# A change to a kernel

A Trainium2 kernel in raw Bass. Each change is traced through the code before it is run; then its result is given, and at the end why.

## The inputs

From the reference program:

~~~python
D_MODEL = 1024
BATCH = 1
SEQ = 512
DEPTH = 1
GRID_W = 64
CTX_LEN = 256
SSD_HEADS = 8
SSD_HEAD_DIM = 64
SSD_INNER = SSD_HEADS * SSD_HEAD_DIM
SSD_STATE = 64
SSD_GROUPS = 2
SSD_CONV = 5
SSD_XBC = SSD_INNER + 2 * SSD_GROUPS * SSD_STATE
SSD_COLS = SSD_INNER + SSD_XBC + 2 * SSD_HEADS
HG_HEADS = 4
HG_DK = 128
HG_DV = 128
HG_INNER = HG_HEADS * HG_DV
HG_COLS = 5 * HG_INNER
D_MIX = SSD_INNER + HG_INNER
IN_COLS = SSD_COLS + HG_COLS
CHUNK = 64
N_EXPERTS = 32
TOP_K = 4
D_FF = D_MODEL
SWIGLU_ALPHA = 1.702
SWIGLU_LIMIT = 7.0
MOE_BLOCK = 128
EPS = 1e-6
kernel_name = 'hybrid_ssd_hgrn2_moe_diffusion_block'
_drawn_inputs = setup_inputs
def setup_inputs(seed: int = 0) -> dict:
    key = jax.random.key(seed)
    ks = jax.random.split(key, 26)
    f32 = jnp.float32
    nrm = lambda k, shape, s: jax.random.normal(k, shape, f32) * s
    dt0 = jnp.exp(jax.random.uniform(ks[10], (DEPTH, 2, SSD_HEADS), f32, math.log(1e-3), math.log(1e-1)))
    return {
        'x': nrm(ks[0], (BATCH, SEQ, D_MODEL), 1.0),
        'c': nrm(ks[1], (BATCH, D_MODEL), 1.0),
        'ctx': nrm(ks[2], (BATCH, CTX_LEN, D_MODEL), 1.0),
        'c_ctx': nrm(ks[3], (D_MODEL,), 1.0),
        'ada_w': nrm(ks[4], (DEPTH, D_MODEL, 6 * D_MODEL), 0.5 * D_MODEL ** -0.5),
        'ada_b': nrm(ks[5], (DEPTH, 6 * D_MODEL), 0.02),
        'mix_pre_norm': 1.0 + nrm(ks[6], (DEPTH, D_MODEL), 0.02),
        'mix_post_norm': 1.0 + nrm(ks[7], (DEPTH, D_MODEL), 0.02),
        'w_in': nrm(ks[8], (DEPTH, D_MODEL, IN_COLS), D_MODEL ** -0.5),
        'w_out': nrm(ks[9], (DEPTH, D_MIX, D_MODEL), D_MIX ** -0.5),
        'ssd_conv_w': nrm(ks[11], (DEPTH, SSD_CONV, SSD_XBC), SSD_CONV ** -0.5),
        'ssd_conv_b': nrm(ks[12], (DEPTH, SSD_XBC), 0.02),
        'ssd_dt_bias': dt0 + jnp.log(-jnp.expm1(-dt0)),
        'ssd_a_log': jnp.log(jax.random.uniform(ks[13], (DEPTH, 2, SSD_HEADS), f32, 1.0, 16.0)),
        'ssd_d': 1.0 + nrm(ks[14], (DEPTH, SSD_HEADS), 0.1),
        'ssd_norm': 1.0 + nrm(ks[15], (DEPTH, SSD_INNER), 0.02),
        'hg_lb': 1.0 + nrm(ks[16], (DEPTH + 1, 2, HG_INNER), 0.1),
        'hg_norm': 1.0 + nrm(ks[17], (DEPTH, HG_INNER), 0.02),
        'ffn_pre_norm': 1.0 + nrm(ks[18], (DEPTH, D_MODEL), 0.02),
        'ffn_post_norm': 1.0 + nrm(ks[19], (DEPTH, D_MODEL), 0.02),
        'router_w': nrm(ks[20], (DEPTH, D_MODEL, N_EXPERTS), D_MODEL ** -0.5),
        'router_b': nrm(ks[21], (DEPTH, N_EXPERTS), 0.01),
        'moe_w1': nrm(ks[22], (DEPTH, N_EXPERTS, D_MODEL, 2 * D_FF), D_MODEL ** -0.5),
        'moe_b1': nrm(ks[23], (DEPTH, N_EXPERTS, 2 * D_FF), 0.02),
        'moe_w2': nrm(ks[24], (DEPTH, N_EXPERTS, D_FF, D_MODEL), D_FF ** -0.5),
        'moe_b2': nrm(ks[25], (DEPTH, N_EXPERTS, D_MODEL), 0.02),
    }
def setup_inputs(seed=0):
    import zlib
    import numpy as np
    out = dict(_drawn_inputs(seed))
    spreads = {}
    factors = {'ctx': 5.511,
     'c_ctx': 6.275,
     'mix_pre_norm': 2.938,
     'mix_post_norm': 3.113,
     'ssd_conv_b': 3.393,
     'ssd_norm': 4.904,
     'hg_lb': 8.0,
     'hg_norm': 5.884,
     'ffn_post_norm': 25.707,
     'router_b': 4.283,
     'moe_b1': 8.0,
     'moe_b2': 8.0,
     'ssd_d': 2.751}
    for name, (base, spread) in spreads.items():
        noise = np.random.default_rng([zlib.crc32(name.encode()), seed]).standard_normal(out[name].shape)
        drawn = base * np.exp(spread * noise) if base else spread * noise
        out[name] = __import__('jax').numpy.asarray(drawn.astype(out[name].dtype))
    for name, factor in factors.items():
        out[name] = (out[name] * factor).astype(out[name].dtype)
    return out
~~~

## The kernel

This version passes the check below. Parts that the changes do not touch are left out, as marked.

~~~python
from contextlib import ExitStack
import numpy as np
import concourse.bass as bass
from concourse import mybir
F32 = mybir.dt.float32
BF16 = mybir.dt.bfloat16
F16 = mybir.dt.float16
U32 = mybir.dt.uint32
ALU = mybir.AluOpType
ACT = mybir.ActivationFunctionType
AX = mybir.AxisListType.X
P = 128
D = 1024
KD = D // P
SEQ, CTX = 512, 256
GRID_W = 64
ROWS = SEQ // GRID_W
NL, NCX = SEQ // P, CTX // P
NT = NL + NCX
# ... lines 20 to 25 left out
NE, TOPK, DFF = 32, 4, 1024
ALPHA, LIMIT = 1.702, 7.0
EPS = 1e-6
NONE = 4096.0
PAIRS = NE // 2
HEAVY, MID, LIGHT, SMALL = P, 3 * P // 4, P // 2, P // 4
N_HEAVY, N_SMALL = 6, 4
MOST = PAIRS + 21
NIT = MOST + 1
NCOL = 2 * NIT
# ... lines 36 to 38 left out
CW = CONV - 4
# ... lines 40 to 46 left out
ROOM = dict(zip(LOADS[4:], "BCAAACAB" + "AAADAAA" + "BAB"))
# ... lines 48 to 100 left out
    m.append(np.eye(P, dtype=bool))
# ... lines 102 to 134 left out
def program(nc, x, ctx_in, cols, rows, w_ada, w_in, w_out, w_rt, w1, w2, bb, cf_in, cu_in, rc_in, out):
    with ExitStack() as es:
        sems = {}
        def sem(n):
            if n not in sems:
                sems[n] = es.enter_context(nc.semaphore(n))
            return sems[n]
        def sb(n, shape, dt=F32):
            return es.enter_context(nc.sbuf_tensor(n, shape, dt))
        cf = sb("cf", [P, NCF])
        cu = sb("cu", [P, 7, P], U32)
        ident, le, ge, gt, lt, ones, iota = [cf[:, i * P:(i + 1) * P] for i in range(7)]
        colv = sb("colv", [P, NCC])
        rowv = sb("rowv", [P, NSM])
        row = {n: rowv[:, RR[n] - RR["snorm"]:RR[n] - RR["snorm"] + w] for n, w in
               (("snorm", 512), ("hnorm", 512), ("dtb", 16), ("alog", 16), ("dsk", 8), ("rb", 32))}
# ... lines 151 to 156 left out
        ss = sb("ss", [P, 3, 8])
# ... lines 158 to 171 left out
        def at(o, n, pat=None, **kw):
            v = arena[:, o:o + n]
            return v.rearrange(pat, **kw) if pat else v
        HT, W0, LA0, K0, CXR0 = take(KD * 768), take(8192), take(4096), take(4096), take(6 * CW)
# ... lines 176 to 179 left out
        W = {r: at(o, 4096, "p (k n) -> p k n", k=KD) for r, o in (("A", W0), ("B", W0 + 4096), ("C", S0), ("D", QV0))}
# ... lines 181 to 205 left out
        SS = at(K0 + 2048, 2048, "p (d c n) -> p d c n", d=2, c=NL)
# ... lines 207 to 222 left out
        ROOMS = [4096 * r for r in range(4)] + [16384, 20480, 32768, 36864, 24576, 28672]
        room = [at(o, 4096, "p (k n) -> p k n", k=4) for o in ROOMS]
        wr = [r[:, 2 * j:2 * j + 2, :] for r in room for j in range(2)]
        HALVES = (3, 9)
        M0 = 40960
        xg = at(M0, 1024)
        xgT = at(M0 + 1024, 1024, "p (k t) -> p k t", k=KD)
        xgTL = rowv[:, 0:512].rearrange("p (k t) -> p k t", k=KD)
        glu, lin, sg = [at(M0 + 2048 + 512 * j, 512) for j in range(3)]
        aT = at(M0 + 3584, 1024, "p (k t) -> p k t", k=KD)
        aTL = [at(M0 + o, 256, "p (k t) -> p k t", k=4) for o in (2048 + 256, 3072 + 256)]
        aTS = [at(M0 + o, 256, "p (k t) -> p k t", k=KD) for o in (2048 + 256,)][0]
        yv = at(M0 + 4608, 1024)
# ... lines 236 to 250 stand in the diff
            assert rpos[0] <= M0 + 5632
            return rpos[0] - n
        identb, leb, onesb = [at(rtake(P // 2), P // 2).bitcast(BF16) for _ in range(3)]
        M3b, KMb = [at(rtake(NL * NE // 2), NL * NE // 2).bitcast(BF16).rearrange("p (c e) -> p c e", c=NL) for _ in range(2)]
        rc = at(rtake(NRC), NRC)
        rcv = {n: rc[:, s] for n, s in RC.items()}
        kept = at(rtake(SEQ), SEQ)[0:NE]
        xrank, kmt = [at(rtake(SEQ // 2), SEQ // 2).bitcast(F16)[0:NE] for _ in range(2)]
# ... lines 259 to 267 left out
        Rk = cuf[:, 0:NL * NCOL].bitcast(F32).rearrange("p (c n) -> p c n", c=NL)
        KS = cuf[:, NL * NCOL:NL * NCOL + NL * NCOL // 2].bitcast(BF16).rearrange("p (c n) -> p c n", c=NL)
# ... lines 270 to 283 left out
        gate = sb("gate", [P, NL, TOPK])
        gsum = sb("gsum", [P, NL, 1])
        glast = sb("glast", [P, TOPK, NL])
# ... lines 287 to 290 left out
        ixM, spM = [sb(n, [P, w], U32) for n, w in (("ixM", 4), ("spM", 2))]
        ones3 = sb("ones3", [35, P], BF16)
        pall = es.enter_context(nc.psum_tensor("pall", [P, 8, 512], F32))
        ps = [pall[:, b, :] for b in range(8)]
        xn_d = nc.dram_tensor("xn_d", (SEQ, D), F32, kind="Internal").ap()
        x1_d = nc.dram_tensor("x1_d", (SEQ, D), F32, kind="Internal").ap()
        yp_d = nc.dram_tensor("yp_d", (SEQ * TOPK, D), F32, kind="Internal").ap()
        g_d = nc.dram_tensor("g_d", (1, D), F32, kind="Internal").ap()
# ... lines 299 to 308 left out
            def done(ins, s):
                ins.then_inc(sem(s), 1)
                n[s] = n.get(s, 0) + 1
                eng.wait_ge(sem(s), n[s])
# ... lines 313 to 319 left out
        def pair(i, base=0):
            return lambda a, b: a * i + (a * base + b)
# ... lines 322 to 325 left out
        def _(sp):
# ... lines 327 to 331 left out
            def load(i):
# ... lines 333 to 337 left out
                if name == "ada":
                    b, l = j // 4, j % 4
                    src = w_ada[256 * l:256 * l + 256, 2048 * b:2048 * b + 2048]
                    to = adaw[:, l] if b == 0 else Wk[ROOM[name, j]]
                elif name == "out":
                    src = w_out[j]
                    to = W[ROOM[name, j]]
                else:
                    o, n = COL[name]
                    src = w_in[:, KD * o:KD * (o + n)]
                    to = W[ROOM[name, j]][:, :, 0:n]
# ... lines 349 to 389 left out
            for j, o in enumerate((LA0, K0)):
                nc.sync.dma_start(at(o, 2048, "p (c n) -> p c n", c=2), x[256 * j:256 * j + 256, :].rearrange("(c p) n -> p c n", p=P))\
                  .then_inc(sem("res_in"), 16)
            def weights(r, e):
                return w1[e, r % 4] if r < 8 else w2[e, r - 8]
            def load_room(r, e):
                nc.sync.dma_start(room[r], weights(r, e).rearrange("a p (k n) -> p (a k) n", k=4)).then_inc(sem(f"room_in{r}"), 16)
            def load_half(r, j, e):
                nc.sync.dma_start(wr[2 * r + j], weights(r, e)[:, :, 2048 * j:2048 * j + 2048].rearrange("a p (k n) -> p (a k) n", k=2))\
                  .then_inc(sem(f"room_in{r}"), 16)
# ... lines 400 to 404 left out
            sp.wait_ge(sem("gates_ready"), 1)
            nc.sync.dma_start(g_d, gw[0:1, 1, :]).then_inc(sem("g_out"), 16)
# ... lines 407 to 409 left out
            sp.wait_ge(sem("bias_stored"), 48)
            load_bias_heavy(FIRST_E)
            for c in range(NL):
                sp.wait_ge(sem("x1_ready"), c + 1)
                nc.sync.dma_start(x1_d[c * P:(c + 1) * P, :], x1[c]).then_inc(sem("rows_out"), 16)
                sp.wait_ge(sem("xn_ready"), c + 1)
                nc.sync.dma_start(xn_d[c * P:(c + 1) * P, :], x1n[c]).then_inc(sem("rows_out"), 16)
                if c == 2:
                    sp.wait_ge(sem("unit_done"), len(UNITS))
# ... lines 419 to 423 left out
            sp.wait_ge(sem("rows_out"), 32 * NL)
            sp.wait_ge(sem("rows_summed"), NL + 1)
            for r, j in ((3, 1), (9, 1)):
                load_half(r, j, FIRST_E)
            sp.wait_ge(sem("routed"), 1)
            sp.wait_ge(sem("rows_out"), 32 * NL)
            last = sp.value_load(cnt_u[0:1, 1:2], min_val=PAIRS - 1, max_val=MOST - 1)
            def expert(n):
                return bass.ds(sp.value_load(eid[0:1, bass.ds(n, 1)], min_val=0, max_val=NE - 1), 1)
            def load_w1(kind, e, n):
                for r in range(4 * kind, 4 * kind + 4):
                    if n is not None:
                        sp.wait_ge(sem(("heavy_up", "light_up")[kind]), n(8, 2 * (r % 4) + 2))
                    load_room(r, e)
            def load_w2(e, n, o):
                for r in (8, 9):
                    sp.wait_ge(sem("down"), n(8, o + 2 * (r - 8) + 2))
                    load_room(r, e)
            def load_pair(n):
                el0, eh, el = [expert(n(2, j)) for j in (1, 2, 3)]
                load_w1(0, eh, n)
                sp.wait_ge(sem("bias_free"), n(2, 1))
                load_bias_heavy(eh)
                load_w2(el0, n, 0)
                load_w1(1, el, n)
                sp.wait_ge(sem("bias_free"), n(2, 2))
                load_bias_light(el)
                load_w2(eh, n, 4)
            el = expert(1)
            load_bias_light(el)
            load_w1(1, el, None)
# ... lines 455 to 473 stand in the diff
            mm = nc.tensor.matmul
            tp = nc.tensor.transpose
            def unit(u, part=None):
                name, j = u
# ... lines 478 to 489 left out
                elif name.startswith("out") and j:
                    pe.wait_ge(sem("r_sq"), NT + 2 * j - 1)
# ... lines 492 to 772 left out
                last.then_inc(sem("rows_summed"), 1)
# ... lines 774 to 806 left out
                    last.then_inc(sem("rows_summed"), 1)
# ... lines 808 to 821 left out
            last.then_inc(sem("route_step"), 1)
            for c in range(NL):
                last = mm(ps[1][0:NE, c * P:(c + 1) * P], M3b[:, c, :], identb, start=True, stop=True)
            last.then_inc(sem("route_step"), 1)
# ... lines 826 to 828 left out
            last.then_inc(sem("route_step"), 1)
            for c in range(NL):
                last = mm(ps[4][0:NE, c * P:(c + 1) * P], KMb[:, c, :], identb, start=True, stop=True)
            last.then_inc(sem("route_step"), 1)
# ... lines 833 to 841 left out
            def pick_first(b, h):
# ... lines 843 to 846 left out
                last.then_inc(sem("xg_turned"), 1)
            pe.wait_ge(sem("placed"), 1)
# ... lines 849 to 851 left out
            mm(ps[0][0:1, NE + 2:NE + 3], ovn, ones[0:NE, 0:1], start=True, stop=True).then_inc(sem("route_step"), 1)
# ... lines 853 to 860 left out
            mm(ps[0][0:1, 64:64 + NCOL], ecolh, pall_, start=True, stop=True).then_inc(sem("route_step"), 1)
            mids = pe.value_load(cnt_u[0:1, 0:1], min_val=PAIRS - N_HEAVY - 1, max_val=MOST - N_HEAVY - 1)
# ... lines 863 to 865 left out
            def landed(r, count):
                pe.wait_ge(sem(f"room_in{r}"), count + (16 if r in HALVES else 0))
            def up_heavy(hf, s):
# ... lines 869 to 873 left out
                last.then_inc(sem("heavy_up"), 1)
            def up_light(hf, s):
                for k2 in range(2):
                    for g in range(2):
                        k = 2 * s + k2
                        last = mm(ps[hf][64 * g:64 * g + 64], xgTL[:, k, :], wr[8 + 4 * hf + s][:, k2, g * 512:(g + 1) * 512],
                                  start=False, stop=k == KD - 1)
                last.then_inc(sem("light_up"), 1)
            def down_heavy(s):
                for k2 in range(2):
                    for n2 in range(2):
                        k = 2 * s + k2
# ... lines 886 to 896 stand in the diff
                for k2 in range(2):
                    for g in range(4):
                        k = 2 * s + k2
                        last = mm(ps[0][32 * g:32 * g + 32], xgTL[:, k, 0:SMALL],
                                  wr[8 + 4 * (g // 2) + s][:, k2, (g % 2) * 512:(g % 2 + 1) * 512], start=False, stop=k == KD - 1)
                last.then_inc(sem("light_up"), 1 if s < 3 else 5)
            def down_small(s):
                for k2 in range(2):
                    for g in range(4):
                        k = 2 * s + k2
                        last = mm(ps[4][32 * g:32 * g + 32, 0:256], aTS[:, k, :], wr[16 + s][:, k2, g * 256:(g + 1) * 256],
                                  start=False, stop=k == KD - 1)
                last.then_inc(sem("down"), 1)
# ... lines 910 to 930 left out
            def up_rest(s):
# ... lines 932 to 936 left out
                last.then_inc(sem("heavy_up"), 1 if s < 3 else 5)
# ... lines 938 to 945 left out
            def down_mid(s):
# ... lines 947 to 955 left out
                last.then_inc(sem("down"), 1)
            def do_heavy(n, small, mid_next, first):
# ... lines 958 to 977 left out
                pe.wait_ge(sem("y_ready"), n(2, 1))
                bias_heavy(4, 2048).then_inc(sem("bias_free"), 1)
                pe.wait_ge(sem("aT_ready"), n(4, 2))
# ... lines 981 to 984 left out
                pe.wait_ge(sem("aT_ready"), n(4, 3))
# ... lines 986 to 1004 left out
            def do_mid(n, more=True):
# ... lines 1006 to 1024 left out
                pe.wait_ge(sem("aT_ready"), n(4, 2))
                pe.wait_ge(sem("xgT_ready"), n(3, 3))
                bias_light(0, 0)
                for s in range(4):
                    if s % 2 == 0:
                        landed(4 + s // 2, n(16, 16))
                    up_light(0, s)
# ... lines 1032 to 1042 stand in the diff
                pe.wait_ge(sem("aT_ready"), n(4, 3))
                for s in range(4):
# ... lines 1045 to 1050 stand in the diff
                pe.wait_ge(sem("y_ready"), n(2, 2))
                bias_small(4, 2048, 256).then_inc(sem("bias_free"), 1)
                pe.wait_ge(sem("aT_ready"), n(4, 5))
                for s in range(4):
# ... lines 1055 to 1061 stand in the diff
                bias_light(1, 1024)
                for s in range(4):
                    if s % 2 == 0:
                        landed(6 + s // 2, n(16, 16))
# ... lines 1066 to 1081 stand in the diff
                if SMALLS[i]:
                    do_small(n, rselS if SMALLS[i + 1] else rselL)
                else:
                    do_light(n, True)
            with pe.Fori(0, mids) as i:
                n = pair(i, N_HEAVY)
                do_mid(n)
# ... lines 1089 to 1105 stand in the diff
            done = chained(act)
            act.wait_ge(sem("consts_in"), 32)
            act.wait_ge(sem("mod_ready"), 1)
            A(sc[:, :, 0:2], colv[:, CC["c"]].rearrange("p (k s) -> p k s", s=2), ACT.Silu).then_inc(sem("sc_ready"), 1)
# ... lines 1110 to 1152 left out
            def root_x(t):
                act.wait_ge(sem("r_ms"), t + 1)
                A(ss[:, 2, t:t + 1], ss[:, 1, t:t + 1], ACT.Sqrt).then_inc(sem("r_rt"), 1)
            def order_x(t):
                for h in range(2):
                    n, c = 2 * t + h, t - NCX
                    act.wait_ge(sem("h_read"), n + 1)
                    to = hT[:, 4 * h:4 * h + 4, CTX:CTX + SEQ].rearrange("p k (g r) -> p k r g", r=ROWS)
# ... lines 1161 to 1311 left out
                act.wait_ge(sem("r_ms"), NT + 2 * c + 1)
# ... lines 1313 to 1315 left out
                act.wait_ge(sem("r_ms"), NT + 2 * c + 2)
                A(ss[:, 2, c:c + 1], ss[:, 1, c:c + 1], ACT.Sqrt).then_inc(sem("r_rt"), 1)
            def keep_rows(c):
                if c:
                    act.wait_ge(sem("rows_summed"), c + 1)
                for h in range(2):
                    act.wait_ge(sem("hx_turned"), 2 * c + h + 1)
                    A(hxT[:, 4 * h:4 * h + 4, :].rearrange("p k t -> p (k t)"), ps[3 + 4 * h], ACT.Copy).then_inc(sem("hx_read"), 1)
# ... lines 1324 to 1342 left out
            act.wait_ge(sem("route_step"), 2)
            A(kept, ps[1][0:NE, :], ACT.Copy).then_inc(sem("route_kept"), 1)
            act.wait_ge(sem("route_step"), 4)
            A(kmt, ps[4][0:NE, :], ACT.Copy).then_inc(sem("route_kept"), 1)
            act.wait_ge(sem("top_sub"), 1)
            A(gate[:].rearrange("p c k -> p (c k)"), gate[:].rearrange("p c k -> p (c k)"), ACT.Exp).then_inc(sem("top_exp"), 1)
            act.sem_inc(sem("y_ready"), 1)
# ... lines 1350 to 1358 left out
            def gate_heavy(n):
                act.wait_ge(sem("glu_ready"), n)
                A(sg, glu, ACT.Sigmoid, scale=ALPHA).then_inc(sem("sg_ready"), 1)
            def gate_light(n, by=1):
                act.wait_ge(sem("glu_ready"), n)
                A(sg[:, 0:256], glu[:, 0:256], ACT.Sigmoid, scale=ALPHA).then_inc(sem("sg_ready"), by)
            for h in range(2):
                act.wait_ge(sem("xg_turned"), h + 1)
                spread_first(h, 3 - 2 * h)
            act.wait_ge(sem("routed"), 1)
            mids = act.value_load(cnt_u[0:1, 0:1], min_val=PAIRS - N_HEAVY - 1, max_val=MOST - N_HEAVY - 1)
            def see_light(n, small=False):
                act.wait_ge(sem("xg_turned"), n(3, 3))
                modulate(xgTL, SMALL if small else LIGHT, 1)
            def see_next(n, w):
                act.wait_ge(sem("xg_turned"), n(3, 5))
                modulate(xgT, w, 2)
            def keep_y(n, w=D):
                act.wait_ge(sem("down"), n(8, 4))
                act.wait_ge(sem("light_moved"), n(1, 1))
                A(yv[:, 0:w], pall[:, 4:6, :].rearrange("p b n -> p (b n)")[:, 0:w], ACT.Copy).then_inc(sem("y_ready"), 1)
            def do_light(n, more=True):
                gate_light(n(4, 4))
# ... lines 1382 to 1389 stand in the diff
                act.wait_ge(sem("down"), n(8, 8))
                act.wait_ge(sem("heavy_moved"), n(1, 2))
                A(yv[:, 0:256], ps[4][:, 0:256], ACT.Copy).then_inc(sem("y_ready"), 1)
            for i in range(N_HEAVY):
                n = pair(i)
# ... lines 1395 to 1404 left out
            with act.Fori(0, mids) as i:
# ... lines 1406 to 1412 left out
                do_light(n)
            n = pair(mids, N_HEAVY)
            gate_light(n(4, 1))
            see_light(n)
# ... lines 1417 to 1430 stand in the diff
        def _(v):
            tt, ts, stt, cp = nc.vector.tensor_tensor, nc.vector.tensor_scalar, nc.vector.scalar_tensor_tensor, nc.vector.tensor_copy
            done = chained(v)
            def mean(s, col, width, count):
                v.wait_ge(sem(f"{s}_sq"), count)
                done(ts(ss[:, 1, col], ss[:, 0, col], 1.0 / width, EPS, ALU.mult, ALU.add), f"{s}_ms")
                v.wait_ge(sem(f"{s}_rt"), count)
                done(nc.vector.reciprocal(ss[:, 1, col], ss[:, 2, col]), "v_chain")
# ... lines 1439 to 1443 left out
            def store_x(t):
                for h in range(2):
                    v.wait_ge(sem("x_turned"), 2 * t + h + 1)
                    ks = slice(4 * h, 4 * h + 4)
                    to = hT[:, ks, t * P:(t + 1) * P] if t < NCX else hN[:, ks, (t - NCX) * P:(t - NCX + 1) * P]
# ... lines 1449 to 1493 left out
            done(nc.vector.tensor_reduce(quad[:], ident.rearrange("p (g j) -> p j g", g=4), AX, ALU.add), "v_chain")
# ... lines 1495 to 1502 left out
            for c in range(NL):
                cs = slice(c * P, (c + 1) * P)
# ... lines 1505 to 1652 left out
            for n, (d, t) in enumerate(STEPS):
# ... lines 1654 to 1660 left out
                else:
                    c = t - NCX
                    to = SS[:, d, c + 1 - 2 * d, :]
# ... lines 1664 to 1713 left out
                v.wait_ge(sem("rows_summed"), 1)
# ... lines 1715 to 1722 left out
                v.wait_ge(sem("r_sq"), n)
# ... lines 1724 to 1727 left out
                v.wait_ge(sem("res_in"), 32)
# ... lines 1729 to 1735 left out
                v.wait_ge(sem("rows_summed"), c + 2)
# ... lines 1737 to 1802 left out
                last.then_inc(sem("placed"), 1)
# ... lines 1804 to 1834 left out
            v.wait_ge(sem("route_step"), 1)
# ... lines 1836 to 1838 left out
            done(nc.vector.tensor_reduce(order, cmp, AX, ALU.add), "v_chain")
            done(ts(cm3, rcv["edges"][0:NE], order, None, ALU.is_gt), "v_chain")
            done(nc.vector.tensor_reduce(hvn, cm3, AX, ALU.add), "v_chain")
# ... lines 1842 to 1847 left out
            v.wait_ge(sem("route_step"), 3)
            v.wait_ge(sem("route_kept"), 1)
            done(tt(xrank, ps[2][0:NE, :], kept, ALU.mult), "v_chain")
            v.wait_ge(sem("route_step"), 5)
# ... lines 1852 to 1861 left out
            v.wait_ge(sem("route_step"), 6)
# ... lines 1863 to 1871 left out
            def swiglu(b, w, n, by=1):
                u = pall[:, b:b + w, :].rearrange("p b (n w) -> p b n w", w=2)
                g3, l3 = [a[:, 0:256 * w].rearrange("p (b n) -> p b n", b=w) for a in (glu, lin)]
                v.wait_ge(sem("aT_ready"), n)
                ts(g3, u[:, :, :, 0], LIMIT, None, ALU.min).then_inc(sem("glu_ready"), by)
                ts(l3, u[:, :, :, 1], LIMIT, -LIMIT, ALU.min, ALU.max).then_inc(sem("u_read"), by)
                v.wait_ge(sem("glu_ready"), n + (by - 1))
                v.wait_ge(sem("u_read"), n + (by - 1))
                stt(l3, l3, 1.0, g3, ALU.add, ALU.mult).then_inc(sem("lin_ready"), by)
                v.wait_ge(sem("lin_ready"), n + (by - 1))
                v.wait_ge(sem("sg_ready"), n + (by - 1))
                tt(lin[:, 0:256 * w], lin[:, 0:256 * w], sg[:, 0:256 * w], ALU.mult).then_inc(sem("act_ready"), by)
# ... lines 1884 to 1892 left out
            def turn_act(parts, n):
# ... lines 1894 to 1896 left out
                last.then_inc(sem("aT_ready"), 1)
            def turn_light(n, small):
                v.wait_ge(sem("xg_in"), n(32, 16))
                turn(xgTL, xg[:, 0:256 if small else 512], 1 if small else 2).then_inc(sem("xg_turned"), 1)
            def turn_next(n, mid):
                v.wait_ge(sem("xg_in"), n(32, 32))
                if mid:
                    v.wait_ge(sem("xr_in"), n(16, 32 - 16 * N_HEAVY))
# ... lines 1905 to 1908 left out
                last.then_inc(sem("xg_turned"), 2)
            v.sem_inc(sem("aT_ready"), 1)
# ... lines 1911 to 1913 left out
            done(nc.vector.tensor_reduce(gsum[:].rearrange("p c a -> p (c a)"), gate[:], AX, ALU.add), "v_chain")
            done(nc.vector.reciprocal(gsum[:], gsum[:]), "v_chain")
            done(tt(gate[:], gate[:], gsum[:].to_broadcast([P, NL, TOPK]), ALU.mult), "v_chain")
            def keep_slots(n, to, ix):
                v.wait_ge(sem("heavy_moved"), n(1, 1))
                v.wait_ge(sem("idx_ready"), n(2, 1))
                cp(to, ix).then_inc(sem("sp_ready"), 1)
                v.wait_ge(sem("sp_ready"), n(2, 1))
            def keep_light(n):
                v.wait_ge(sem("light_moved"), n(1, 1))
# ... lines 1924 to 1929 stand in the diff
                    swiglu(0, 1, n(4, 3), 2)
                    v.wait_ge(sem("act_ready"), n(4, 4))
                    turn(aTS, lin[:, 0:256], 1).then_inc(sem("aT_ready"), 2)
                else:
                    v.wait_ge(sem("light_up"), n(8, 4))
                    swiglu(0, 1, n(4, 3))
                    turn_act([(aTL[0], 0, 256, 2)], n(4, 3))
# ... lines 1937 to 1942 stand in the diff
                    turn_act([(aTL[1], 0, 256, 2)], n(4, 4))
            for i in range(N_HEAVY):
                n = pair(i)
                keep_slots(n, spH[:], ixH[:, 1:2])
                if i + 1 < N_HEAVY:
# ... lines 1948 to 1950 left out
                v.wait_ge(sem("heavy_up"), n(8, 4))
# ... lines 1952 to 1960 left out
                v.wait_ge(sem("heavy_up"), n(8, 8))
# ... lines 1962 to 1964 left out
            mids = v.value_load(cnt_u[0:1, 0:1], min_val=PAIRS - N_HEAVY - 1, max_val=MOST - N_HEAVY - 1)
            with v.Fori(0, mids) as i:
# ... lines 1967 to 1975 left out
                choose_light(n(2, 3), False)
                v.wait_ge(sem("heavy_up"), n(8, 8))
                swiglu(1, 2, n(4, 2))
                turn_act([(aT[:, 4:8], 0, 256, 2), (aT[:, :, 64:MID], 256, 256, 1)], n(4, 2))
# ... lines 1980 to 2033 stand in the diff
                src = xn_d.rearrange("a (g n) -> (a g) n", g=g) if g > 1 else xn_d
                return pool.indirect_dma_start(xg[:, o:o + D // g], None, src, bass.IndirectOffsetOnAxis(ap=ix, axis=0),
                                               bounds_check=g * SEQ - 1, oob_is_err=False)
            pool.sem_inc(sem("heavy_moved"), 1)
# ... lines 2038 to 2042 left out
            mids = pool.value_load(cnt_u[0:1, 0:1], min_val=PAIRS - N_HEAVY - 1, max_val=MOST - N_HEAVY - 1)
            def gather_first(n, mid):
                pool.wait_ge(sem("idx_ready"), n(2, 3))
                pool.wait_ge(sem("xg_turned"), n(3, 3))
# ... lines 2047 to 2052 left out
            def scatter(g, ix, src):
                to = yp_d.rearrange("a (g n) -> (a g) n", g=g) if g > 1 else yp_d
                return pool.indirect_dma_start(to, bass.IndirectOffsetOnAxis(ap=ix, axis=0), src, None,
                                               bounds_check=g * SEQ * TOPK - 1, oob_is_err=False)
            def scatter_first(n, mid, moved):
                pool.wait_ge(sem("y_ready"), n(2, 2))
                pool.wait_ge(sem("sp_ready"), n(2, 1))
                pool.sem_inc(sem("moving"), 1)
                if not mid:
                    scatter(1, spH[:, 0:1], yv).then_inc(sem("heavy_out"), 16)
                else:
                    scatter(2, spM[:, 0:1], yv[:, 0:512]).then_inc(sem("heavy_out"), 16)
                    scatter(4, spM[:, 1:2], yv[:, 512:768]).then_inc(sem("heavy_out"), 16)
                pool.wait_ge(sem("heavy_out"), moved)
                pool.sem_inc(sem("heavy_moved"), 1)
            def move_second(n, small, next_small):
                pool.wait_ge(sem("idx_ready"), n(2, 4))
                pool.wait_ge(sem("xg_turned"), n(3, 5))
                pool.sem_inc(sem("moving"), 1)
                gather(ixL[:, 0:1], 4 if next_small else 2).then_inc(sem("xg_in"), 16)
                pool.wait_ge(sem("y_ready"), n(2, 3))
# ... lines 2074 to 2076 left out
                scatter(g, spL[:, 0:1], yv[:, 0:D // g]).then_inc(sem("light_out"), 16)
                pool.wait_ge(sem("light_out"), n(16, 16))
                pool.sem_inc(sem("light_moved"), 1)
            for i in range(N_HEAVY):
                n = pair(i)
                gather_first(n, i + 1 == N_HEAVY)
                scatter_first(n, False, n(16, 16))
                move_second(n, SMALLS[i], SMALLS[i + 1])
            with pool.Fori(0, mids) as i:
                n = pair(i, N_HEAVY)
                gather_first(n, True)
                scatter_first(n, True, pair(i)(32, 16 * N_HEAVY + 32))
                move_second(n, False, False)
            n = pair(mids, N_HEAVY)
            pool.wait_ge(sem("zero_ready"), 1)
# ... lines 2092 to 2103 stand in the diff
    import concourse.bacc as bacc
    from concourse.bass_utils import run_bass_kernel_spmd
    f = [np.asarray(a) for a in (c, c_ctx, mix_pre_norm, ffn_pre_norm, ssd_conv_w, ssd_conv_b, ada_b)]
    c_, cc_, mp, fp, cw, cb, ab = f
    def col(a):
        return np.ascontiguousarray(a.reshape(-1, P).T)
    cvec = np.stack([col(c_), col(cc_)], 2).reshape(P, 16)
    cwt = np.stack([col(cw[0, k]) for k in range(TAPS)], 2).reshape(P, 30)
    cols = np.ascontiguousarray(np.concatenate([cvec, col(mp), col(fp), cwt, col(cb), col(ab)], 1))
# ... lines 2113 to 2121 left out
    w2 = np.asarray(moe_w2)[0].reshape(NE, 2, 4, P, 1024).transpose(0, 1, 3, 2, 4).reshape(NE, 2, P, 4096)
# ... lines 2123 to 2133 left out
~~~

## The check

Each version is built for the chip and then run in the instruction-level simulator with its race detector on. The run must end, and the outputs must be finite and agree with the reference within bounds. A version can fail by a data race, a semaphore race, a deadlock, NaN or inf, wrong values, a read of memory that it has not written, or a refusal by the build. The simulator fills memory that was never written with NaN and refuses most reads of bytes that still belong to an earlier tile.

## Change 1, to the kernel above

~~~diff
--- before.py
+++ after.py
@@ -236,15 +236,16 @@
         bpt = at(M0 + 5632, 1536).bitcast(BF16)
         BIASH, BIASL = slice(0, 3), slice(32, 35)
         assert M0 + 5632 + 1536 <= ARENA
-        fx = at(0, 4096, "p (b n) -> p b n", b=NL)
-        gw2 = at(12288, 1024)
-        fin = [at(o, 4096, "p (k n) -> p k n", k=TOPK) for o in (4096, 8192, 14336, 18432)]
-        fo = at(32768, 4096, "p (b n) -> p b n", b=NL)
-        junk3 = at(M0 + 2048, 1024)
-        zero = at(13312, 512)
-        picked = at(M0, SEQ)
-        placed = at(M0 + SEQ, NL * P, "p (c t) -> p c t", c=NL)
-        dg = at(CXR0, 2048, "p (c k t) -> p c k t", c=NL, k=TOPK)
+        LASTW = (0, 2)
+        fin = [at(ROOMS[r], 4096, "p (k n) -> p k n", k=TOPK) for r in (1, 3, 4, 5)]
+        fo = [f[:, 0, :] for f in fin]
+        fx = at(ROOMS[8], 4096, "p (b n) -> p b n", b=NL)
+        gw2, junk3 = [at(ROOMS[9] + 1024 * j, 1024) for j in range(2)]
+        zero = at(M0, 512)
+        picked, pickedM, pickedR = [at(M0 + SEQ * (j + 1), SEQ) for j in range(3)]
+        placed, placedM, placedR = [a.rearrange("p (c t) -> p c t", c=NL) for a in (picked, pickedM, pickedR)]
+        yvL = sg
+        SUMS = (0, 2, 6, 4)
         rpos = [HN0]
         def rtake(n):
             rpos[0] += n
@@ -455,19 +456,23 @@
             with sp.Fori(0, last) as i:
                 load_pair(pair(i))
             n = pair(last)
-            load_w2(expert(n(2, 1)), n, 0)
+            e = expert(n(2, 1))
+            sp.wait_ge(sem("heavy_up"), n(8, 2))
+            for j, r in enumerate(LASTW):
+                nc.sync.dma_start(room[r], w2[e, j].rearrange("a p (k n) -> p (a k) n", k=4)).then_inc(sem(f"room_in{r}"), 16)
             sp.wait_ge(sem("heavy_up"), n(8, 8))
-            nc.sync.dma_start(fx, x1_d.rearrange("(c p) n -> p c n", p=P)).then_inc(sem("res_in"), 16)
-            nc.sync.dma_start(gw2, g_d.to_broadcast([P, D])).then_inc(sem("res_in"), 16)
             sp.wait_ge(sem("all_scattered"), 1)
             for c in range(NL):
                 if c == 2:
                     sp.wait_ge(sem("light_up"), n(8, 4))
                 nc.sync.dma_start(fin[c], yp_d[c * P * TOPK:(c + 1) * P * TOPK, :].rearrange("(p k) n -> p k n", k=TOPK))\
                   .then_inc(sem(f"fin_in{c}"), 16)
+            sp.wait_ge(sem("down"), n(8, 4))
+            nc.sync.dma_start(gw2, g_d.to_broadcast([P, D])).then_inc(sem("res_in"), 16)
+            nc.sync.dma_start(fx, x1_d.rearrange("(c p) n -> p c n", p=P)).then_inc(sem("res_in"), 16)
             for c in range(NL):
                 sp.wait_ge(sem("out_ready" if c < NL - 1 else "out_last"), c + 1 if c < NL - 1 else 1)
-                nc.sync.dma_start(out[c * P:(c + 1) * P, :], fo[:, c]).then_inc(sem("out_done"), 16)
+                nc.sync.dma_start(out[c * P:(c + 1) * P, :], fo[c]).then_inc(sem("out_done"), 16)
             sp.wait_ge(sem("out_done"), 16 * NL)
         @block.tensor
         def _(pe):
@@ -886,11 +891,11 @@
                         last = mm(ps[4 + n2], aT[:, k, :], wr[16 + s][:, k2, n2 * 512:(n2 + 1) * 512],
                                   start=False, stop=k == KD - 1)
                 last.then_inc(sem("down"), 1)
-            def down_light(s):
+            def down_light(s, at):
                 for k2 in range(2):
                     for g in range(2):
                         k = 2 * s + k2
-                        last = mm(ps[4][64 * g:64 * g + 64], aTL[k // 4][:, k % 4, :], wr[16 + s][:, k2, g * 512:(g + 1) * 512],
+                        last = mm(ps[4][64 * g:64 * g + 64], aTL[k // 4][:, k % 4, :], wr[at[s]][:, k2, g * 512:(g + 1) * 512],
                                   start=False, stop=k == KD - 1)
                 last.then_inc(sem("down"), 1)
             def up_small(s):
@@ -1032,11 +1037,6 @@
                 if more:
                     pe.wait_ge(sem("pm_ready"), n(2, 4))
                     find_slots(rselL)
-                else:
-                    pe.wait_ge(sem("placed"), 2)
-                    for c in range(NL):
-                        last = tp(ps[3][:, c * P:(c + 1) * P], placed[:, c, :], ident)
-                    last.then_inc(sem("placed_turned"), 1)
                 pe.wait_ge(sem("y_ready"), n(2, 1))
                 bias_mid(4, 2048)
                 bias_rest(5, 2048, 256).then_inc(sem("bias_free"), 1)
@@ -1045,6 +1045,12 @@
                     if s % 2 == 0:
                         landed(8 + s // 2, n(32, 16))
                     down_mid(s)
+                    if s == 1 and not more:
+                        pe.wait_ge(sem("placed"), 2)
+                        for b, a in ((3, placed), (6, placedM), (7, placedR)):
+                            for c in range(NL):
+                                last = tp(ps[b][:, c * P:(c + 1) * P], a[:, c, :], ident)
+                        last.then_inc(sem("placed_turned"), 1)
             def do_small(n, rsel):
                 pe.wait_ge(sem("pm_ready"), n(2, 4))
                 find_slots(rsel)
@@ -1055,7 +1061,7 @@
                     if s % 2 == 0:
                         landed(8 + s // 2, n(32, 32))
                     down_small(s)
-            def do_light(n, late):
+            def do_light(n, late, more=True):
                 if late:
                     pe.wait_ge(sem("pm_ready"), n(2, 4))
                     find_slots(rselL)
@@ -1066,16 +1072,14 @@
                     up_light(1, s)
                 pe.wait_ge(sem("y_ready"), n(2, 2))
                 bias_light(4, 2048).then_inc(sem("bias_free"), 1)
-                pe.wait_ge(sem("aT_ready"), n(4, 4))
-                for s in range(2):
-                    if s % 2 == 0:
-                        landed(8 + s // 2, n(32, 32))
-                    down_light(s)
-                pe.wait_ge(sem("aT_ready"), n(4, 5))
-                for s in range(2, 4):
-                    if s % 2 == 0:
-                        landed(8 + s // 2, n(32, 32))
-                    down_light(s)
+                for h in range(2):
+                    pe.wait_ge(sem("aT_ready"), n(4, 4 + h))
+                    if more:
+                        landed(8 + h, n(32, 32))
+                    else:
+                        landed(LASTW[h], n(16, 32))
+                    for s in range(2 * h, 2 * h + 2):
+                        down_light(s, range(16, 20) if more else [2 * r + j for r in LASTW for j in range(2)])
             for i in range(N_HEAVY):
                 n = pair(i)
                 do_heavy(n, SMALLS[i], i + 1 == N_HEAVY, i == 0)
@@ -1089,17 +1093,27 @@
                 do_light(n, False)
             n = pair(mids, N_HEAVY)
             do_mid(n, False)
-            do_light(n, False)
-            pe.wait_ge(sem("gates_ready"), 2)
+            do_light(n, False, False)
+            def pick_mid(c):
+                cs = slice(c * P, (c + 1) * P)
+                for h in range(2):
+                    mm(ps[SUMS[c] + h], pickedM[64 * h:64 * h + 64, cs], yv[64 * h:64 * h + 64, 0:512], start=True, stop=False)
+                for g in range(4):
+                    mm(ps[SUMS[c] + g // 2][:, 256 * (g % 2):256 * (g % 2) + 256], pickedR[32 * g:32 * g + 32, cs],
+                       yv[32 * g:32 * g + 32, 512:768], start=False, stop=False)
+            def pick_light(c):
+                cs = slice(c * P, (c + 1) * P)
+                for h in range(2):
+                    last = mm(ps[SUMS[c] + h], picked[64 * h:64 * h + 64, cs], yvL[64 * h:64 * h + 64], start=False, stop=True)
+                last.then_inc(sem("last_added"), 1)
             pe.wait_ge(sem("placed_kept"), 1)
+            for c in range(NL - 1):
+                pick_mid(c)
             pe.wait_ge(sem("y_ready"), n(2, 3))
             for c in range(NL):
-                mm(ps[4 + c], picked[64:128, c * P:(c + 1) * P], yv[64:128, 0:512], start=True, stop=True).then_inc(sem("last_added"), 1)
-                mm(ps[c], picked[0:64, c * P:(c + 1) * P], yv[0:64, 0:512], start=True, stop=False)
-                pe.wait_ge(sem(f"fin_in{c}"), 16)
-                for k in range(TOPK):
-                    last = mm(ps[c], dg[:, c, k, :], fin[c][:, k, 0:512], start=False, stop=k == TOPK - 1)
-                last.then_inc(sem("rows_summed"), 1)
+                if c == NL - 1:
+                    pick_mid(c)
+                pick_light(c)
         @block.scalar
         def _(act):
             A = nc.scalar.activation
@@ -1382,8 +1396,9 @@
                 if not more:
                     A(ss[:, 2, 7:8], ones[:, 0:1], ACT.Sqrt)
                 act.wait_ge(sem("down"), n(8, 8))
-                act.wait_ge(sem("heavy_moved"), n(1, 2))
-                A(yv[:, 0:512], ps[4], ACT.Copy).then_inc(sem("y_ready"), 1)
+                if more:
+                    act.wait_ge(sem("heavy_moved"), n(1, 2))
+                A(yv[:, 0:512] if more else yvL, ps[4], ACT.Copy).then_inc(sem("y_ready"), 1)
             def do_small(n):
                 gate_light(n(4, 4), 2)
                 see_next(n, P)
@@ -1417,14 +1432,14 @@
             gate_heavy(n(4, 2))
             gate_light(n(4, 3))
             act.wait_ge(sem("placed_turned"), 1)
-            A(picked, ps[3], ACT.Copy).then_inc(sem("placed_kept"), 1)
+            for to, b in ((picked, 3), (pickedM, 6), (pickedR, 7)):
+                last = A(to, ps[b], ACT.Copy)
+            last.then_inc(sem("placed_kept"), 1)
             keep_y(n, 768)
             do_light(n, False)
             for c in range(NL):
                 act.wait_ge(sem("f_sum"), c + 1)
-                A(junk3[:, 512:D], fo[:, c, 512:D], ACT.Square, accum_out=ss[:, 0, 4 + c:5 + c])
-                act.wait_ge(sem("rows_summed"), NL + c + 2)
-                done(A(junk3[:, 0:512], ps[c], ACT.Square, accum_out=ss[:, 0, c:c + 1]), "r_sq")
+                done(A(junk3, fo[c], ACT.Square, accum_out=ss[:, 0, c:c + 1]), "r_sq")
                 act.wait_ge(sem("r_ms"), NT + 2 * NL + c + 1)
                 A(ss[:, 2, c:c + 1], ss[:, 1, c:c + 1], ACT.Sqrt, scale=1.0 / D).then_inc(sem("r_rt"), 1)
         @block.vector
@@ -1924,6 +1939,11 @@
                 v.wait_ge(sem("idx_ready"), n(2, 2))
                 cp(spL[:], ixL[:, 1:2]).then_inc(sem("sp_ready"), 1)
                 v.wait_ge(sem("sp_ready"), n(2, 2))
+            def add_up(c):
+                v.wait_ge(sem(f"fin_in{c}"), 16)
+                done(ts(fo[c], fo[c], gate[:, c, 0:1], None, ALU.mult), "v_chain")
+                for k in range(1, TOPK):
+                    done(stt(fo[c], fin[c][:, k, :], gate[:, c, k:k + 1], fo[c], ALU.mult, ALU.add), "v_chain")
             def do_light(n, small, next_small, mid_next, more=True):
                 if small:
                     v.wait_ge(sem("light_up"), n(8, 8))
@@ -1937,6 +1957,9 @@
                 if more:
                     number(ixL, offS if next_small else offL, n(2, 4))
                     turn_next(n, mid_next)
+                else:
+                    for c in range(NL - 1):
+                        add_up(c)
                 if not small:
                     v.wait_ge(sem("light_up"), n(8, 8))
                     swiglu(1, 1, n(4, 4))
@@ -1980,54 +2003,55 @@
                 do_light(n, False, False, True)
             n = pair(mids, N_HEAVY)
             keep_slots(n, spM[:], ixM[:].rearrange("p (a b) -> p a b", b=2)[:, :, 1])
-            col = bass.ds(n(2, 1), 1)
-            for k in range(TOPK):
-                last = stt(glast[:, k], KS[:, :, col].rearrange("p c a -> p (c a)"), 2.0 * k, gate[:, :, k], ALU.is_equal, ALU.mult)
-            done(last, "v_chain")
-            done(tt(glast[:, 0:2], glast[:, 0:2], glast[:, 2:4], ALU.add), "v_chain")
-            done(tt(glast[:, 0], glast[:, 0], glast[:, 1], ALU.add), "v_chain")
+            def own_gates(col):
+                for k in range(TOPK):
+                    last = stt(glast[:, k], KS[:, :, col].rearrange("p c a -> p (c a)"), 2.0 * k, gate[:, :, k], ALU.is_equal, ALU.mult)
+                done(last, "v_chain")
+                done(tt(glast[:, 0:2], glast[:, 0:2], glast[:, 2:4], ALU.add), "v_chain")
+                done(tt(glast[:, 0], glast[:, 0], glast[:, 1], ALU.add), "v_chain")
+            def place(to, o, t, col):
+                for c in range(NL):
+                    last = ts(to[:, c, :].rearrange("p (w t) -> p w t", t=t), iota[:, o:o + t].unsqueeze(1).to_broadcast([P, P // t, t]),
+                              Rk[:, c, col], glast[:, 0, c:c + 1], ALU.is_equal, ALU.mult)
+                return last
+            first, second = [bass.ds(n(2, j), 1) for j in range(2)]
+            own_gates(second)
             v.wait_ge(sem("mid_up"), n(1, 1 - N_HEAVY))
             swiglu(0, 1, n(4, 1))
             turn_act([(aT[:, 0:4], 0, 256, 2)], n(4, 1))
             turn_light(n, False)
+            v.wait_ge(sem("xg_turned"), n(3, 3))
+            v.memset(zero, 0.0).then_inc(sem("zero_ready"), 1)
             keep_light(n)
-            v.wait_ge(sem("xg_turned"), n(3, 3))
-            for c in range(NL):
-                last = ts(placed[:, c, :].rearrange("p (w t) -> p w t", w=2), iota[:, 0:LIGHT].unsqueeze(1).to_broadcast([P, 2, LIGHT]),
-                          Rk[:, c, col], glast[:, 0, c:c + 1], ALU.is_equal, ALU.mult)
-            last.then_inc(sem("placed"), 1)
+            done(place(placed, 0, LIGHT, second), "v_chain")
+            own_gates(first)
             v.wait_ge(sem("heavy_up"), n(8, 8))
-            v.memset(zero, 0.0).then_inc(sem("zero_ready"), 1)
             swiglu(1, 2, n(4, 2))
             turn_act([(aT[:, 4:8], 0, 256, 2), (aT[:, :, 64:MID], 256, 256, 1)], n(4, 2))
+            place(placedM, 0, LIGHT, first)
+            place(placedR, LIGHT, SMALL, first).then_inc(sem("placed"), 1)
             do_light(n, False, False, False, False)
-            for c in range(NL):
-                for k in range(TOPK):
-                    last = ts(dg[:, c, k, :], ident, gate[:, c, k:k + 1], None, ALU.mult)
-            last.then_inc(sem("gates_ready"), 1)
+            add_up(NL - 1)
             for c in range(NL + 1):
                 if c < NL:
+                    b = SUMS[c]
                     v.wait_ge(sem("last_added"), c + 1)
-                    v.wait_ge(sem(f"fin_in{c}"), 16)
-                    o = fo[:, c, 512:D]
-                    for k in range(TOPK):
-                        done(stt(o, fin[c][:, k, 512:D], gate[:, c, k:k + 1], o if k else ps[4 + c], ALU.mult, ALU.add),
-                             "f_sum" if k == TOPK - 1 else "v_chain")
+                    done(tt(fo[c].rearrange("p (b n) -> p b n", b=2), fo[c].rearrange("p (b n) -> p b n", b=2), pall[:, b:b + 2, :], ALU.add),
+                         "f_sum")
                 if c:
-                    n, o = NT + 2 * NL + c, fo[:, c - 1]
+                    n, o = NT + 2 * NL + c, fo[c - 1]
                     r = slice(c - 1, c)
+                    if c == NL:
+                        done(tt(fin[c - 1][:, 1, :], o, gw2, ALU.mult), "v_chain")
                     v.wait_ge(sem("r_sq"), n)
-                    done(stt(ss[:, 1, r], ss[:, 0, r], EPS * D, ss[:, 0, 3 + c:4 + c], ALU.add, ALU.add), "r_ms")
+                    done(ts(ss[:, 1, r], ss[:, 0, r], EPS * D, None, ALU.add), "r_ms")
                     v.wait_ge(sem("r_rt"), n)
                     done(nc.vector.reciprocal(ss[:, 1, r], ss[:, 2, r]), "v_chain")
                     v.wait_ge(sem("res_in"), 64)
-                    stt(o[:, 0:512], ps[c - 1], ss[:, 1, r], gw2[:, 0:512], ALU.mult, ALU.mult)
-                    last = stt(o[:, 512:D], o[:, 512:D], ss[:, 1, r], gw2[:, 512:D], ALU.mult, ALU.mult)
                     if c < NL:
-                        last.then_inc(sem("scaled"), 1)
+                        stt(o, o, ss[:, 1, r], gw2, ALU.mult, ALU.mult).then_inc(sem("scaled"), 1)
                     else:
-                        done(last, "v_chain")
-                        tt(o, o, fx[:, c - 1], ALU.add).then_inc(sem("out_last"), 1)
+                        stt(o, fin[c - 1][:, 1, :], ss[:, 1, r], fx[:, c - 1], ALU.mult, ALU.add).then_inc(sem("out_last"), 1)
         @block.gpsimd
         def _(pool):
             def gather(ix, g, o=0):
@@ -2092,12 +2116,14 @@
             pool.wait_ge(sem("sp_ready"), n(2, 2))
             pool.sem_inc(sem("moving"), 1)
             scatter(2, spL[:, 0:1], zero).then_inc(sem("light_out"), 16)
-            scatter_first(n, True, pair(mids)(32, 16 * N_HEAVY + 32))
+            scatter(2, spM[:, 0:1], zero).then_inc(sem("heavy_out"), 16)
+            scatter(4, spM[:, 1:2], zero[:, 0:256]).then_inc(sem("heavy_out"), 16)
             pool.wait_ge(sem("light_out"), n(16, 16))
+            pool.wait_ge(sem("heavy_out"), pair(mids)(32, 16 * N_HEAVY + 32))
             pool.sem_inc(sem("all_scattered"), 1)
             for c in range(NL - 1):
                 pool.wait_ge(sem("scaled"), c + 1)
-                pool.tensor_tensor(fo[:, c], fo[:, c], fx[:, c], ALU.add).then_inc(sem("out_ready"), 1)
+                pool.tensor_tensor(fo[c], fo[c], fx[:, c], ALU.add).then_inc(sem("out_ready"), 1)
 def kernel(x, c, ctx, c_ctx, ada_w, ada_b, mix_pre_norm, mix_post_norm, w_in, w_out, ssd_conv_w, ssd_conv_b, ssd_dt_bias,
            ssd_a_log, ssd_d, ssd_norm, hg_lb, hg_norm, ffn_pre_norm, ffn_post_norm, router_w, router_b, moe_w1, moe_b1,
            moe_w2, moe_b2):
~~~

### Trace

1. Hunks in order.
 - Buffers: `fin` goes to rooms 1, 3, 4, 5, `fo[c]` is `fin[c][:, 0, :]`, `fx` room 8, `gw2`/`junk3` room 9. `zero` is M0..+512, `picked`, `pickedM`, `pickedR` M0+512..2048. `yvL` is `sg`, `SUMS=(0,2,6,4)`.
 - SP: the last light w2 goes to rooms 0 and 2; `fx`/`gw2` load after `down` n(8,4).
 - PE: `down_light` takes slots; twelve transposes into banks 3, 6, 7; `pick_mid`/`pick_light` replace the `dg` matmuls.
 - ACT: three copies, `yvL`, one Square per row block.
 - DVE: `add_up`, `own_gates`, `place`, a new tail.
 - Pool: zeros are scattered for the mid block too; the last pair's `scatter_first` call is gone.

2. Rooms 0 and 2. Is room 2 free at `heavy_up` n(8,2), where `load_w1` asks n(8,6)? That spacing fits the heavy form, where `wr[4*hf+s]` finishes hf 0 first. The last pair is mid: `up_rest` signals `1 if s < 3 else 5`, so count 2 means its steps 0 and 1. The analogous `up_small` reads `wr[8 + 4*(g//2) + s]`, that is both halves per step: rooms 4 and 6 at s=0,1, rooms 5 and 7 at s=2,3; the same form without the 8 would be rooms 0 and 2 at s=0,1, rooms 1 and 3 at s=2,3. That matches LASTW. The body of `up_rest` and the place of the other mid half are left out, so this is consistent rather than proved.

3. Landing counts. Room 0 gets one load for pair 0 and one per `load_pair`; through the last pair that is n(16,16), and the extra load makes n(16,32). `landed(LASTW[h], n(16, 32))` matches, and rooms 0 and 2 are not in HALVES. The slots are [0,1,4,5], which are `wr[2r+j]`. With `more`, `range(16,20)[s]` is the old `16+s`. `e = expert(n(2,1))` is the same column as the removed load.

4. `fin`. Rooms 1 and 3 are filled after `heavy_up` n(8,8), which only follows the last `up_rest`. Rooms 4 and 5 belong to `up_light(0, s)` through `wr[8..11]`; c=2 waits `light_up` n(8,4), and c=3 follows on SP. `fx` and `gw2` wait `down` n(8,4), after all four `down_mid` steps have read rooms 8 and 9. `junk3` is written after `f_sum`, which follows `last_added` from PE, so it comes later still.

5. M0 area. `zero` covers the first half of xg. DVE waits `xg_turned` n(3,3) before the memset, the light turn of xg; no gather remains, since `turn_light` waited `xg_in` n(32,16). `place(placed...)` at M0+512 follows that wait. `placedM` and `placedR` lie on xgT (M0+1024..2048): the wait `heavy_up` n(8,8) stands before them, so the mid up matmuls have read xgT, and the light ones use `xgTL` in rowv.

6. `glast` is reused. `done(place(placed, ...), "v_chain")` completes the readers before `own_gates(first)` rewrites it. The last `placedR` write carries `placed` 2; earlier writes complete first because the Vector queue is FIFO, as the Trainium skill's PSUM page states.

7. Deadlock question: PE waits `placed` 2 in `do_mid`, between `down_mid(1)` and `down_mid(2)`. DVE reaches that increment after `turn_act(..., n(4, 2))` with no further wait, and PE already waited `aT_ready` n(4,3), which is that turn. DVE then waits `fin_in` in `add_up`. SP needs `all_scattered`; Pool needs `zero_ready` and `sp_ready` n(2,2), both signalled earlier, and no longer `y_ready`. `light_up` n(8,4) is issued in `do_mid` before `placed` is awaited. No cycle.

8. ACT: `gate_light(n(4,3))`, then `placed_turned`, copies, `keep_y`. PE's `do_light` waits `y_ready` n(2,2) only after `up_light(1)`. The wait `heavy_moved` n(1,2) is skipped in the last pair, and Pool's removed `heavy_moved` increment goes with it; the yv copy now goes to `yvL`, so the scatter guard is not needed. One `moving` increment also disappears; no printed line waits for it.

9. `yvL` overlaps `aTL[1]` (M0+3328..3584). ACT writes it after `down` n(8,8), so PE has finished reading `aTL`; the sg half was read before `act_ready`. `yv` keeps the mid result undisturbed.

10. Banks. c=0 uses banks 0,1: PE waited `aT_ready` n(4,5), after the DVE read of bank 1. c=1 uses 2,3 and c=2 uses 6,7: bank 2 was read by the mid swiglu, and 3, 6, 7 by ACT, closed by `placed_kept`. c=3 uses 4,5 and comes after `y_ready` n(2,3), the ACT read of bank 4. Each bank begins with one full 512-column `start=True`, the rest accumulate, and `pick_light` stops it.

11. Layout. The mid scatter used `yv[:,0:512]` as two 64-slot halves and `512:768` as four 32-slot quarters. `placedM` repeats 64 slots twice, `placedR` repeats iota 64:96 four times; the transposes give K=64 and K=32 operands whose column targets, 512h and 256g, agree. Base partition 96 is among the 0/32/64/96 the TensorE page allows.

12. Suspicion: `pickedR` g=0 and g=1 are different row tiles writing the same bank one after another, and likewise g=2 and g=3. The Trainium skill's PSUM page says two TensorE writes from different row tiles of one tiling mode into one bank × quadrant can collide on the chip. They write disjoint columns in one queue, and matmuls start and complete in program order; whether the detector models this overlap is not shown. It remains the main doubt.

13. Counts: `heavy_out` reaches 96+32·mids+32, equal to the awaited value. `res_in` is 32+32=64. In the c==NL branch `gw2` is read before that iteration's `res_in` wait, but trips 1 to 3 already waited 64 on the same engine. `r_sq` and `r_ms` advance once per c as awaited.

14. Arithmetic: fin rows of the last pair are zero, and the picks add gate·y for both of its blocks. `accum_out` covers all 1024 columns, then `EPS*D` and `scale=1/D`. The last block forms o·gw2 in `fin[3][:, 1, :]`, already consumed by `add_up(3)`, then scales it and adds fx. `tt` takes one PSUM input; Pool touches only SBUF.

15. No certain fault appears. The riskiest new access is the early w2 load into room 2, covered by `sp.wait_ge(sem("heavy_up"), n(8, 2))` given the both-halves order of `up_rest`; second is the row-tile sharing of step 12. The forecast is a pass; if it fails, a data race is the likeliest.

Verdict before the run: it passes the check (chance of passing: 71 in 100).

### Result

The version failed with a data race.

~~~text
PsumBankConflict: PSUM bank conflict (core 0): PE WRITE(pall) and the earlier PE WRITE(pall) both use PSUM bank 0, partitions 0-31, and nothing orders them: the earlier instruction is PE instruction #3937 and engine PE is only synchronized with PE instructions through #3916. PSUM collision: two Tensor Engine matmuls from different row tiles (stationary operands at SBUF partitions 0 and 32, tiling mode 32x128) write the same PSUM bank quadrant (partitions 0-127 and 0-127) without ordering. The PE array runs different row tiles of one tiling mode concurrently; on trn2 this is NRT error 1004 (PSUM_COLLISION) at 4 or more fp32 columns per matmul and silently wrong sums at 1-2 columns.
Prior Instruction I-3478 :  PE Matmult out=[dt.float32@pall_set:[[4096, 128], [1, 256]]] in=[dt.float32@arena_set+46080:[[48152, 32], [1, 256]], dt.float32@arena_set+42496:[[48152, 32], [1, 128]]] start_tensor_calc=False stop_tensor_calc=False tile_size=(32, 128) tile_position=(0, 0) 
Current Instruction I-3479 :  PE Matmult out=[dt.float32@pall_set+256:[[4096, 128], [1, 256]]] in=[dt.float32@arena_set+1586944:[[48152, 32], [1, 256]], dt.float32@arena_set+1583360:[[48152, 32], [1, 128]]] start_tensor_calc=False stop_tensor_calc=False tile_size=(32, 128) tile_position=(32, 0) 
~~~

## Trying a fix

Step 12 found it. Instructions I-3478 and I-3479 are `pickedR` with g=0 and g=1, row tiles 0 and 32 of mode 32x128, both in bank 0; queue order does not separate them. g=2 and g=3 repeat this in bank 1, likewise for every c. A completion wait can separate them.

~~~diff
--- before.py
+++ after.py
@@ -1099,7 +1099,10 @@
                 for h in range(2):
                     mm(ps[SUMS[c] + h], pickedM[64 * h:64 * h + 64, cs], yv[64 * h:64 * h + 64, 0:512], start=True, stop=False)
-                for g in range(4):
-                    mm(ps[SUMS[c] + g // 2][:, 256 * (g % 2):256 * (g % 2) + 256], pickedR[32 * g:32 * g + 32, cs],
-                       yv[32 * g:32 * g + 32, 512:768], start=False, stop=False)
+                for g in (0, 2, 1, 3):
+                    last = mm(ps[SUMS[c] + g // 2][:, 256 * (g % 2):256 * (g % 2) + 256], pickedR[32 * g:32 * g + 32, cs],
+                              yv[32 * g:32 * g + 32, 512:768], start=False, stop=False)
+                    if g == 2:
+                        last.then_inc(sem("rows_summed"), 1)
+                        pe.wait_ge(sem("rows_summed"), NL + c + 2)
             def pick_light(c):
                 cs = slice(c * P, (c + 1) * P)
~~~

Quarters 0 and 2 write different banks, and their completion is awaited before quarters 1 and 3. `rows_summed` needs no new semaphore: the kernel before the change awaited `NL + c + 2` after one tail increment per c, so it holds `NL + 1` there, and the change removed those tail increments. The wait concerns PE work alone and cannot deadlock. A hidden fault in the new tail, or 64-row matmuls beside 32-row ones, remains the risk. Chance of passing: 83 in 100.

The patched version passed the check.

The run confirms that one completion wait per `c` clears the reported collision and that no other fault shows; it was not run on a chip. The patch cures the fault: `g` 1 and 3, and all that PE issues after them, are held until `g` 0 and 2 have completed. Row tiles sent to different banks need no such wait.

## Why change 1 failed

The deciding rule is stated by the message and by the Trainium skill's PSUM page, which agree: different row tiles of one tiling mode may not write one bank and quadrant at the same time. Disjoint columns are no excuse. Before the change, `picked[64:128, ...]` went to `ps[4 + c]` and `picked[0:64, ...]` to `ps[c]`, separate banks, and the `dg` matmuls contracted over all partitions. A chip would be harmed, by the measurement on that page.

The trace in hindsight. Step 12 went wrong in its weighing. It found the exact pairs and cited the right rule, then set it against "They write disjoint columns in one queue, and matmuls start and complete in program order". Ordered starts and ends do not keep two matmuls from overlapping: the TensorE page shows row tiles running concurrently about 4 ns apart. Leaving it to whether "the detector models this overlap" was unneeded, since the chip rule decides.

The bank index `g // 2` beside `pickedR[32 * g:32 * g + 32, cs]` already gave two row tiles per bank with no wait between.

Step 11 checked that base partition 96 is legal, but not what that tile shares a bank with. Step 15's "No certain fault appears" was therefore false, and it ranked the room 2 load above what step 12 had called the main doubt.

To carry over. When matmuls take operands of 32 or 64 rows at different start partitions, list the bank and quadrants each row tile writes; two different row tiles of one mode into one bank and quadrant need a completion wait or an explicit drain between them, even on disjoint columns of one queue.
